# A change to a kernel

A Trainium2 kernel in raw Bass. Each change is traced through the code before it is run; then its result is given, and at the end why.

## The inputs

From the reference program:

~~~python
D_MODEL = 1024
BATCH = 1
SEQ = 256
DEPTH = 2
GRID_W = 64
CTX_LEN = 256
A_WIDTH = D_MODEL // 4
A_GROUPS = 4
A_GDIM = A_WIDTH // A_GROUPS
CHUNK = 128
B_HEAD_DIM = 64
B_HEADS = (D_MODEL // 2) // B_HEAD_DIM
B_KV_HEADS = B_HEADS // 4
B_WIDTH = B_HEADS * B_HEAD_DIM
WINDOW = 128
BLOCK = 128
C_V_DIM = 64
C_QK_DIM = C_V_DIM // 2
C_HEADS = (D_MODEL // 4) // C_V_DIM
C_WIDTH = C_HEADS * C_V_DIM
Q_BLOCK = 128
MIX_WIDTH = A_WIDTH + B_WIDTH + C_WIDTH
PROJ_SIZES = (2 * A_WIDTH, B_WIDTH, B_KV_HEADS * B_HEAD_DIM, B_KV_HEADS * B_HEAD_DIM,
              C_HEADS * 2 * C_QK_DIM, C_HEADS * 2 * C_QK_DIM, C_WIDTH)
PROJ_WIDTH = sum(PROJ_SIZES)
D_FF = 256 * ((8 * D_MODEL // 3 + 255) // 256)
CONV_W = 3
ROPE_BASE = 10000.0
EPS = 1e-6
N_MIXERS = 2
N_HEADS = 8
KV_HEADS = 2
GROUP = N_HEADS // KV_HEADS
HEAD_DIM = D_MODEL // N_HEADS
Q_DIM = N_HEADS * HEAD_DIM
KV_DIM = KV_HEADS * HEAD_DIM
AXIS_DIM = HEAD_DIM // 2
AXIS_PAIRS = AXIS_DIM // 2
D_FF_2 = 2816
def setup_inputs(seed=0):
    out = dict(first_inputs(seed))
    for name, value in second_inputs(seed + 1).items():
        if name != "x":
            out[name + "_2"] = value
    return out
def setup_inputs(seed=0):
    import zlib
    import numpy as np
    out = dict(_drawn_inputs(seed))
    spreads = {}
    factors = {'b_ada': 3.798,
     'norm1_g': 8.0,
     'norm2_g': 8.0,
     'a_bs': 8.0,
     'b_qnorm': 8.0,
     'b_knorm': 8.0,
     'b_sink': 8.0,
     'c_qnorm': 8.0,
     'c_knorm': 8.0,
     'c_lam': 8.0,
     'c_subln': 56.928,
     'conv_b': 8.0,
     'g_pre_mix_2': 3.428,
     'g_post_mix_2': 21.528,
     'g_post_ffn_2': 23.712,
     'g_q_2': 21.843,
     'g_k_2': 23.475,
     'b_pool_2': 64.0,
     'pool_scale_2': 29.264,
     'conv_b_2': 28.447,
     'b_mod_2': 3.312,
     'g_pre_ffn_2': 7.162}
    for name, (base, spread) in spreads.items():
        noise = np.random.default_rng([zlib.crc32(name.encode()), seed]).standard_normal(out[name].shape)
        drawn = base * np.exp(spread * noise) if base else spread * noise
        out[name] = __import__('jax').numpy.asarray(drawn.astype(out[name].dtype))
    for name, factor in factors.items():
        out[name] = (out[name] * factor).astype(out[name].dtype)
    return out
~~~

## The kernel

This version passes the check below. Parts that the changes do not touch are left out, as marked.

~~~python
import math
from contextlib import ExitStack
import numpy as np
import concourse.bass as bass
from concourse import mybir
F32, F32R, BF16 = mybir.dt.float32, mybir.dt.float32r, mybir.dt.bfloat16
ALU = mybir.AluOpType
ACT = mybir.ActivationFunctionType
AX = mybir.AxisListType
P = 128
D = 1024
KT = D // P
# ... lines 13 to 16 left out
NLAYER = 4
IS_L = [True, True, False, False]
TN = [512, 512, 512, 256]
TT = [512, 256, 256, 256]
# ... lines 21 to 28 left out
BASE = [sum(LAYER_BLOCKS[:l]) for l in range(NLAYER + 1)]
# ... lines 30 to 32 left out
TPROJ = [17, 16, 12, 8]
LAYER_TILES = [TPROJ[l] + NOUT[l] + NUP + KT for l in range(NLAYER)]
TBASE = [sum(LAYER_TILES[:l]) for l in range(NLAYER + 1)]
# ... lines 36 to 40 left out
L_QK = ["ck0", "ck1", "cq0", "cq1", "bk", "bq0", "bq1", "bq2", "bq3"]
S_PROJ = ["k0", "k1"] + [f"q{h}" for h in range(8)] + ["v0", "v1"]
S_QK = ["k0", "k1"] + [f"q{h}" for h in range(8)]
# ... lines 44 to 81 left out
def qk_kind(l, name):
    if IS_L[l]:
        kind = name[0]
        isk = name[1] == "k"
        return kind, (2 if kind == "b" else 4), (4 if isk else TT[l] // P), name[:2]
    return "s", 1, (4 if name[0] == "k" else 2), ("gk" if name[0] == "k" else "gq")
def stat_cols(l):
# ... lines 89 to 91 left out
    for n in names:
        kind, nh, nt, _ = qk_kind(l, n)
# ... lines 94 to 98 left out
def build(nc, A):
    ctx = ExitStack()
    with ctx:
# ... lines 102 to 177 left out
        SM = sb("SM", [P, 576], at=w0 + 87808)
# ... lines 179 to 188 left out
        banks = [ctx.enter_context(nc.psum_tensor(f"B{i}", [P, 512], F32)) for i in range(8)]
        GB, MODP, STAT, RB = banks[4], banks[5], banks[6], banks[7]
# ... lines 191 to 193 left out
        tab_in = [sem(f"tab_in{l}") for l in range(NLAYER)]
        raw_ready = [sem(f"raw_ready{s}") for s in range(4)]
        hi_done, lo_done, blk_used, drained = sem("hi_done"), sem("lo_done"), sem("blk_used"), sem("drained")
# ... lines 197 to 210 left out
        qsq, qstat, qrs, qrr, qre, qrb, qnorm, qrot, qrope, chain = (
            sem("qsq"), sem("qstat"), sem("qrs"), sem("qrr"), sem("qre"), sem("qrb"), sem("qnorm"), sem("qrot"),
            sem("qrope"), sem("chain"))
# ... lines 214 to 224 left out
        def vec(l, name, k=0, n=1):
            c = VCOL[l, name] + k
            return VEC[:, c:c + n]
# ... lines 228 to 252 left out
        def proj_tokens(l, name):
            if l == 0:
                return 512
            if IS_L[l]:
                return 512 if name[:2] in ("bk", "ck", "bv", "cv") else 256
            return 512 if name[0] in "kv" else 256
# ... lines 259 to 261 left out
        qk_names = [L_QK, L_QK, S_QK]
# ... lines 263 to 272 left out
        def qk_tile(l, q):
            return SQK[:, q, :] if not IS_L[l] else QC[q][:] if q < 4 else QKB[:, q - 4, :]
# ... lines 275 to 296 left out
        OB = {"c": banks[6], "b": banks[7]}
# ... lines 298 to 303 left out
        def proj_tiles(l):
            names, out, b = proj_names[l], [], 0
            while b < len(names):
# ... lines 307 to 312 left out
                nq = proj_tokens(l, name) // P
                per = 512 // (P * blocks)
                for q in range(0, nq, per):
                    out.append(dict(b=b, name=name, blocks=blocks, qs=list(range(q, q + per)), last=q + per == nq))
                b += blocks
            assert len(out) == TPROJ[l]
# ... lines 319 to 329 stand in the diff
                    + [("c", h, banks[6 + h]) for h in range(nq // 2)])
        STEPS = [None, None, {4 * j + 8: [j] for j in range(4)}]
        MIXES = [mixes(0), mixes(1)]
        NMIX = [len(MIXES[0]), len(MIXES[1]), 4]
        assert mt_base == [0, NMIX[0], NMIX[0] + NMIX[1]]
        def mix_out(l, j, T):
            kind, k, bank = MIXES[l][j]
            if kind == "b":
                return T[:, 2:6, P * k:P * k + P], bank[:].rearrange("p (a b) -> p a b", b=P)
            return T[:, 6:8, 256 * k:256 * k + 256], bank[:].rearrange("p (a t) -> p a t", a=2)
        OUT_BANKS = [[2, 3, 0, 1], [2, 3, 0, 1], [0, 1, 2, 3]]
        norm_count = [8 * sum(w[0] == "n" for _, w in ROUNDS[:r]) for r in range(len(ROUNDS))]
# ... lines 342 to 359 left out
        def _(sp):
            sp.dma_start(CST[:], A["cst"]).then_inc(cst_in, 16)
            sp.dma_start(VEC[:], A["vec"]).then_inc(vec_in, 16)
# ... lines 363 to 370 left out
            def stack(l, q):
                t = proj_tokens(l, L_QK[q])
                sp.wait_ge(qc_lo, 4 * l + q + 1)
                if q == 3:
                    for k in range(2):
                        sp.wait_ge(stacked[k], 256 * (l + 1))
                to, low = (SCK, (0, 0, 1, 1)) if q < 2 else (SCQ, (0, 1, 0, 1))
                for m in range(4):
                    for r in range(4):
                        part = QCL[q] if low[r] else QCH[q % 2]
                        sp.dma_start(to[32 * r:32 * r + 32, 4 * (q % 2) + m, 0:t].bitcast(F32),
                                     part[32 * m:32 * m + 32, 0:t].bitcast(F32)).then_inc(stacked[q], 16)
            for l in range(NLAYER):
                if l < 3:
                    base = sum(NPROJ[:l])
                    if l == 0:
                        for c in range(4):
                            sp.dma_start(MW[:, 2 * c:2 * c + 2].rearrange("p a b c -> p (a b c)"),
                                         A["wmod0"][P * c:P * c + P, :]).then_inc(mw_ready[c], 16)
                            if c in (1, 3):
                                for s in ([0] if c == 1 else [1, 2, 3]):
                                    load(0, s, A["wproj"][s * P:s * P + P, :], 8)
                    for b in range(4 if l == 0 else 0, NPROJ[l]):
                        load((BASE[l] + b) // 4, b % 4, A["wproj"][(base + b) * P:(base + b) * P + P, :], 8)
                    for m in range(8):
                        load((OUT0[l] + m) // 4, m % 4, A["wout"][(8 * l + m) * P:(8 * l + m) * P + P, :], 8)
                        if IS_L[l] and 1 <= m <= 4:
                            stack(l, m - 1)
                else:
                    for s in range(4):
                        load(BASE[l] // 4, s, A["wpool"][P * s:P * s + P, :], 4)
                with sp.Fori(0, NUP // 4, 1) as i:
                    for s in range(4):
                        load(UP0[l] // 4 + i, s, A["wup"][bass.ds((NUP * l + 4 * i + s) * P, P), :], 8)
                with sp.Fori(0, KT, 1) as m:
# ... lines 406 to 414 left out
        def _(gp):
            gp.dma_start(LP[:].rearrange("p a b c -> p (a b c)"), A["lam"]).then_inc(lam_in, 16)
            def unit(g, kt):
                u, row = unit_index(g, kt), (8 * (g - 1) + kt) * P
                if unit_before(u) is not None:
# ... lines 420 to 426 left out
            def weigh(g):
# ... lines 428 to 432 left out
                for n in range(16):
                    win = WIN[g][n % 2][:]
                    gp.wait_ge(win_ready[n % 2], 16 * (8 * w + n // 2 + 1))
                    for v, r in enumerate(WEIGHED[g]):
# ... lines 437 to 439 left out
                        if n < 2:
                            gp.tensor_scalar(acc, win, c, None, ALU.mult).then_inc(weighed, 1)
# ... lines 442 to 444 left out
                        gp.tensor_scalar(WTMP[g], win, c, None, ALU.mult).then_inc(w_mul, 1)
# ... lines 446 to 450 left out
            def tables(l):
                if l:
                    gp.wait_ge(blk_used, BASE[l])
                if IS_L[l]:
                    gp.dma_start(TAB[:], A["tab_l"]).then_inc(tab_in[l], 16)
                    gp.dma_start(WST[:].rearrange("p a b -> p (a b)"), A["ws"][P * l:P * l + P, :]).then_inc(
                        tab_in[l], 16)
                    gp.dma_start(BS[:].rearrange("p a b -> p (a b)"), A["bs"][P * l:P * l + P, :]).then_inc(
                        tab_in[l], 16)
                elif l == 2:
                    gp.dma_start(TAB[:, 0:640], A["tab_s"]).then_inc(tab_in[l], 16)
                else:
                    gp.dma_start(CNT[:].rearrange("p a b -> p (a b)"), A["cnt"]).then_inc(tab_in[l], 16)
            def spread(l, q):
                col, _, _ = scols[l]
                _, nh, nt, _ = qk_kind(l, qk_names[l][q])
                c = 120 + col[qk_names[l][q]]
# ... lines 468 to 471 left out
                gp.tensor_copy(RE[:, q % 2, 0:nt * P].rearrange("p (a b) -> p a b", b=P // nh),
                               SM[:, c:c + nt * nh].unsqueeze(2).broadcast_to((P, nt * nh, P // nh))
                               ).then_inc(qre, 1)
            def proj(l):
                for i in range(NSLOT[l]):
                    if l == 2 and i == 3:
# ... lines 478 to 484 stand in the diff
            gp.wait_ge(mw_ready[3], 16)
            tables(0)
            unit(1, 0)
            unit(1, 1)
# ... lines 489 to 528 left out
        def _(act):
            act_f = nc.scalar.activation
            def hi_split(n4, s, kts):
# ... lines 532 to 534 left out
                act_f(WH[s][:, 0:kts, :], RAW[s][:, 0:kts, :], ACT.Copy).then_inc(hi_done, 1)
# ... lines 536 to 538 left out
            def row_out(g):
# ... lines 540 to 547 left out
                act_f(ROW[:], GB[:], ACT.Copy).then_inc(gb_ev, 1)
            def first_squares(kt):
# ... lines 550 to 553 left out
                act_f(SQ[:, kt % 2, :] if kt else ACC[:], X[:, kt, :], ACT.Square).then_inc(acc_sq, 1)
            def late_squares(key, c):
                l, which = key
                r = ROUND[key]
                if which[0] == "p":
                    act.wait_ge(drained, TBASE[l] + 2 * c + 2)
# ... lines 560 to 564 left out
                act_f(SQ[:, c % 2, :].rearrange("p (a b) -> p a b", b=256), src, ACT.Square).then_inc(sq_ready, 2)
            def roots(key):
                l, which = key
                r = ROUND[key]
                nt = (TN[l] if which == "n1" else TT[l]) // P
# ... lines 570 to 572 left out
                act_f(RS[:, 0:nt], STAT[:, 0:nt], ACT.Sqrt, scale=1.0 / D, bias=epsc).then_inc(rs_ready, 1)
            def norm_hi(key):
# ... lines 575 to 582 left out
                for kt in range(KT):
                    act.wait_ge(nt_ready, base + kt + 1)
                    for s in range(segs[t]):
                        if key == (3, "n1"):
                            act_f(PW[0][:, kt, 8:264], NORM[t][:, kt % 4, :], ACT.Identity, bias=mod(l, part, kt, 0))
                        out = HG[:, kt, :] if key == (3, "n1") else HH[:, kt, 256 * s:256 * s + 256]
                        ins = act_f(out, NORM[t][:, kt % 4, 256 * s:256 * s + 256],
# ... lines 590 to 603 left out
            def warm(func):
                act_f(WARM[:, warmed[0]:warmed[0] + 1], epsc, func)
                warmed[0] += 1
            def tile_squares(l, which, m, a, bank):
# ... lines 608 to 614 left out
                if not IS_L[l]:
                    act_f(out, bank[:, 0:t], ACT.Square).then_inc(acc_sq, 1)
                    return
                act.wait_ge(drained, (TOUT0[l] if which == "out" else TDOWN0[l]) + m + 1)
                if isinstance(m, int):
                    act_f(out, X[:, m, 0:t], ACT.Square).then_inc(acc_sq, 1)
                else:
                    act_f(SQ[:, a:a + 1, 0:t], X[:, bass.ds(m, 1), 0:t], ACT.Square).then_inc(acc_sq, 1)
            warmed = [0]
            def proj(l):
                col, _, _ = scols[l]
                nq = total([9, 9, 10], l)
# ... lines 627 to 635 stand in the diff
                    if IS_L[l] and q == 2:
                        act.wait_ge(av_sq, 2 * l + 2)
                        act_f(SM[:, 104:104 + TT[l] // 32], SM[:, 240:240 + TT[l] // 32], ACT.Sqrt, scale=1.0 / 64,
                              bias=epsc).then_inc(av_rs, 1)
                    if i < TPROJ[l]:
                        T = TILES[l][i]
                        name, n, bank = T["name"], BASE[l] + T["b"], banks[i % 3]
                        t = proj_tokens(l, name)
                        if T["last"]:
                            act.wait_ge(blk_used, n + T["blocks"])
                        else:
                            part += 1
                            act.wait_ge(tile_mm, part)
                        if name in qk_names[l]:
# ... lines 650 to 656 stand in the diff
                            to = {"bv": VV, "av0": AV, "v0": SV}[name]
                            nqs, w = len(T["qs"]), P * T["blocks"]
# ... lines 659 to 665 stand in the diff
                        c, w = col[name], nh * nt
                        act.wait_ge(qstat, nq + root + 1)
                        act_f(SM[:, c:c + w], STAT[:, c:c + w], ACT.Sqrt, scale=1.0 / {"b": 64, "c": 32, "s": P}[kind],
                              bias=epsc).then_inc(qrs, 1)
                    if i < TPROJ[l] and TILES[l][i]["last"]:
# ... lines 671 to 674 left out
                    if IS_L[l] and i == 5:
                        act.wait_ge(tab_in[l], 48)
                        for k in range(3):
                            src = ident if k == 0 else TAB[:, LT[f"mask{k - 1}"]:LT[f"mask{k - 1}"] + P]
                            ins = act_f(BFC[:, k, :], src, ACT.Copy)
                        ins.then_inc(bfc, 1)
            def copy_pt(l, i, nk):
# ... lines 682 to 684 left out
                act_f(PTS[:, i % 2, 0:nk], banks[2 + i % 2][:, 0:nk], ACT.Copy).then_inc(pt_ev, 1)
            def weave(l):
                S, nq = SLOTS[l], TT[l] // P
                ub, ib = total(NUNIT, l), total(NITEM, l)
                def exps(s):
                    nk = s["keys"][1] - s["keys"][0]
                    for m in range(2):
# ... lines 692 to 696 left out
                        act_f(PB[:, u % 4, 0:nk], SB[u % 4][:, 0:nk], ACT.Exp, bias=SM[:, 320 + s["at"] + m:321 + s["at"] + m],
                              scale=-1.0, accum_out=SM[:, 384 + s["at"] + m:385 + s["at"] + m]).then_inc(p_done, 1)
                    if s["kind"] == "b" and s["last"]:
                        g = s["qt"]
                        act.wait_ge(sink_in, g + 1 + (4 if l else 0))
                        act_f(SM[:, 8 * g:8 * g + 8], SM[:, 8 * g:8 * g + 8], ACT.Exp).then_inc(sink_exp, 1)
                def gated_hi(b):
                    act.wait_ge(amul, 2 * l + b + 1)
                    act_f(HH[:, b, 0:TT[l]], AU[:, b, 0:TT[l]], ACT.Copy).then_inc(a_hi, 1)
                def mean_roots():
                    act.wait_ge(c_sq, total([4, 2], l) + nq)
                    act_f(SM[:, 544:544 + 4 * nq], SM[:, 528:528 + 4 * nq], ACT.Sqrt, scale=1.0 / 64,
                          bias=epsc).then_inc(c_rs, 1)
                def mix_hi(j):
                    out, src = mix_out(l, j, HH)
                    act.wait_ge(mt_mm, mt_base[l] + j + 1)
                    if MIXES[l][j][0] == "c":
                        ins = act_f(out, src, ACT.Copy, scale=LAM[:, l, 3:4])
                    else:
                        ins = act_f(out, src, ACT.Copy)
# ... lines 717 to 731 left out
            def attention(l):
                its = ITEMS[l]
                ub, ib = total(NUNIT, l), total(NITEM, l)
                def exps(it):
# ... lines 736 to 739 left out
                    act_f(PB[:, u % 4, :], SBANK[u % 3][:], ACT.Exp, bias=SM[:, 320 + u:321 + u], scale=-1.0,
                          accum_out=SM[:, 384 + u:385 + u]).then_inc(p_done, 1)
                def mix_hi(j):
                    qt, c, n, m = mix_groups(l)[j]
                    act.wait_ge(mt_mm, mt_base[l] + j + 1)
                    act_f(HH[:, m:m + n, P * qt:P * qt + P], banks[5][:].rearrange("p (a b) -> p a b", b=P),
                          ACT.Copy).then_inc(m_hi, 1)
# ... lines 747 to 753 left out
            def w_out(l):
                for m in range(NOUT[l]):
                    n = OUT0[l] + m
                    bank = banks[OUT_BANKS[l][m % 4]]
                    if m == 6:
                        warm(ACT.Sqrt)
                    if not IS_L[l]:
                        act.wait_ge(blk_used, n + 1)
                        tile_squares(l, "out", m, m % 2, bank)
                        act_f(YB[:, m, :], bank[:, 0:256], ACT.Copy, scale=DER[:, 2, m, 0:1]).then_inc(drained, 1)
                    if m < 6:
                        ahead(n)
                    if IS_L[l]:
                        tile_squares(l, "out", m, m % 2, bank)
            def w_up(l):
                t = TT[l]
                def body(i, last):
                    for j in range(2):
# ... lines 772 to 781 left out
                        act_f(yg, banks[s0][:, 0:t], ACT.Identity, scale=g_w(1), bias=cbg).then_inc(affine, 1)
                        split(n4, s0, last)
                        act.wait_ge(drained, TUP0[l] + 4 * i + s0 + 1)
                        act_f(yg, yg, ACT.Silu).then_inc(silu_done, 1)
                        act.wait_ge(blk_used, 4 * n4 + s0 + 2)
                        if IS_L[l]:
# ... lines 788 to 791 left out
                            act_f(yv, banks[s0 + 1][:, 0:t], ACT.Identity, scale=v_w, bias=cbv).then_inc(affine, 1)
# ... lines 793 to 795 left out
                        else:
                            act.wait_ge(drained, TUP0[l] + 4 * i + s0 + 2)
                        mid = MIDH[t][:, pair, :] if isinstance(i, int) else MIDH[t][:, bass.ds(pair, 1), :]
                        act_f(mid, yv if isinstance(i, int) else Y[:, 2 * j + 1:2 * j + 2, 0:t], ACT.Copy).then_inc(
# ... lines 800 to 804 left out
            def w_down(l):
                def body(i, last):
                    if last:
                        warm(ACT.Sqrt)
                    for a in range(2):
                        for s in range(4):
                            n4 = DOWN0[l] // 4 + 2 * i + a
                            act.wait_ge(blk_used, 4 * n4 + s + 1)
                            if s == 3 and not IS_L[l]:
# ... lines 814 to 820 left out
                                act_f(yb, src, ACT.Copy, scale=gate).then_inc(drained, 1)
# ... lines 822 to 833 left out
            act_f(CV[:, 0:4 * KT], CV[:, 0:4 * KT], ACT.Silu).then_inc(cv_ready, 1)
            for l in range(2):
                act.wait_ge(lam_dots, l + 1)
                act_f(LAM[:, l, 0:2], LAM[:, l, 0:2], ACT.Exp).then_inc(lam_exp, 1)
# ... lines 838 to 842 left out
            for l in range(NLAYER):
# ... lines 844 to 851 left out
                else:
                    act.wait_ge(gw_used, unit_index(10, 3) + 1)
                    for g in range(4):
                        act.wait_ge(pooled, g + 1)
                        act_f(HH[:, 2 * g:2 * g + 2, 0:256], HG[:, 2 * g:2 * g + 2, :], ACT.Copy).then_inc(pool_hi, 1)
# ... lines 857 to 868 left out
        def _(dve):
# ... lines 870 to 889 left out
            def derive(l, slot):
                if slot < 2:
                    g = vec(l, "g1" if slot == 0 else "g2", 0, KT).unsqueeze(2).broadcast_to((P, KT, 2))
                    s0 = 48 * l + (8 if slot == 0 else 32)
                    ins = v.scalar_tensor_tensor(out=DER[:, slot], in0=MOD[:, s0:s0 + KT, :], scalar=1.0, in1=g,
                                                 op0=ALU.add, op1=ALU.mult)
                else:
                    g = vec(l, "p1" if slot == 2 else "p2", 0, KT).unsqueeze(2).broadcast_to((P, KT, 2))
                    s0 = 48 * l + (16 if slot == 2 else 40)
                    ins = v.tensor_tensor(DER[:, slot], MOD[:, s0:s0 + KT, :], g, ALU.mult)
                link(ins)
            def roots(r, nt):
                dve.wait_ge(rs_ready, r + 1)
                v.reciprocal(RR[:, 0:nt], RS[:, 0:nt]).then_inc(rr_ready, 1)
                dve.wait_ge(rb_ready, r + 1)
            def norm(key):
# ... lines 906 to 908 left out
                if key in TURNED:
                    mod_apply(TURNED[key], 1)
                    for slot in {(2, "n2"): (1, 3), (3, "n1"): (2,), (3, "n2"): (1, 3)}[key]:
                        derive(l, slot)
                if r:
                    roots(r, t // P)
                if which[0] == "p":
                    base = 8 * POST[key]
                    def post(c):
# ... lines 918 to 920 left out
                        if key == (3, "p1"):
                            for e in range(2):
                                ins = v.scalar_tensor_tensor(out=out[:, e, :], in0=YB[:, 2 * c + e, :],
                                                             scalar=DER[:, 2, 2 * c + e, 0:1], in1=RB[:, 0:256],
                                                             op0=ALU.mult, op1=ALU.mult)
                        else:
                            ins = v.tensor_tensor(out, YB[:, 2 * c:2 * c + 2, :],
                                                  RB[:, 0:256].unsqueeze(1).broadcast_to((P, 2, 256)), ALU.mult)
# ... lines 929 to 941 left out
                slot, part = (0, 0) if which == "n1" else (1, 3)
# ... lines 943 to 955 left out
                for kt in range(KT):
                    if kt >= 4:
                        dve.wait_ge(nh_ready if key == (3, "n1") else nl_ready, base + kt - 3)
                    for s in range(segs[t]):
                        cols = slice(256 * s, 256 * s + 256)
                        ins = v.scalar_tensor_tensor(out=NORM[t][:, kt % 4, cols], in0=X[:, kt, cols],
                                                     scalar=DER[:, slot, kt, s:s + 1], in1=RB[:, cols],
                                                     op0=ALU.mult, op1=ALU.mult)
# ... lines 964 to 970 left out
            def proj(l):
                names = qk_names[l]
                nq = total([9, 9, 10], l)
                col, _, _ = scols[l]
                def v_squares():
                    n = TT[l] // P
                    dve.wait_ge(drained, TBASE[l] + QS[l])
                    v.tensor_tensor(AVS[:, 0:n, :], AV[:, 0:n, :], AV[:, 0:n, :], ALU.mult).then_inc(av_sq, 1)
# ... lines 979 to 981 left out
                def v_means():
# ... lines 983 to 986 left out
                    v.tensor_tensor(o, o, SM[:, 224:224 + 4 * n].unsqueeze(2).broadcast_to((P, 4 * n, 64)),
                                    ALU.mult).then_inc(vn_ready, 1)
                def rope(q):
                    kind = qk_kind(l, names[q])[0]
                    tab, cc, ss = {"b": (LT, "c64", "s64"), "c": (LT, "c32", "s32"), "s": (ST, "c128", "s128")}[kind]
                    dve.wait_ge(qrot, nq + q + 1)
                    x = qk_tile(l, q)[:, 0:256]
                    v.tensor_tensor(NT[:, q % 2, 0:256], banks[3][:, 0:256], TAB[:, tab[ss]:tab[ss] + 256], ALU.mult)
# ... lines 995 to 1017 stand in the diff
                        dve.wait_ge(qrs, nq + root + 1)
                        v.reciprocal(SM[:, 120 + c:120 + c + nh * nt], SM[:, c:c + nh * nt]).then_inc(qrr, 1)
                    if IS_L[l] and i - QS[l] in (1, 3):
                        v_squares() if i - QS[l] == 1 else v_means()
                    if i < TPROJ[l] and TILES[l][i]["last"]:
# ... lines 1023 to 1026 left out
            def weave(l):
                S, nq = SLOTS[l], TT[l] // P
                ub, ib, gbs = total(NUNIT, l), total(NITEM, l), total(NGROUP, l)
                def minima(s):
# ... lines 1031 to 1039 left out
                    if s["kind"] == "b":
# ... lines 1041 to 1043 left out
                        if s["last"]:
                            dve.wait_ge(nm_done, ub + s["u"] + 2)
                            g = s["qt"]
                            v.tensor_tensor(SM[:, 8 * g:8 * g + 8], SM[:, 314 + at:322 + at], vec(l, "sink", 0, 8),
                                            ALU.add).then_inc(sink_in, 1)
                def combine(s):
# ... lines 1050 to 1053 left out
                    link(v.scalar_tensor_tensor(out=SM[:, 465 + at:466 + at], in0=SM[:, 384 + at:385 + at],
                                                scalar=SM[:, 465 + at:466 + at], in1=LAM[:, l, 2:3], op0=ALU.mult,
                                                op1=ALU.mult))
                    v.scalar_tensor_tensor(out=PB[:, u % 4, 0:nk], in0=PB[:, (u + 1) % 4, 0:nk],
                                           scalar=SM[:, 465 + at:466 + at], in1=PB[:, u % 4, 0:nk], op0=ALU.mult,
                                           op1=ALU.add).then_inc(pd_done, 1)
                def group(s):
                    qt, bank = s["qt"], OB[s["kind"]]
                    dve.wait_ge(pv_mm, ib + s["n"][-1] + 1)
                    if s["kind"] == "b":
# ... lines 1064 to 1068 left out
                        v.tensor_tensor(OT[:, qt, 0:512].rearrange("p (h c) -> p h c", c=64),
                                        bank[:, 0:512].rearrange("p (h c) -> p h c", c=64),
                                        SM[:, 64 + 8 * k:72 + 8 * k].unsqueeze(2).broadcast_to((P, 8, 64)),
                                        ALU.mult).then_inc(group_out, 1)
                        return
                    u0 = s["at"] - 6
                    v.tensor_tensor(OT[:, qt, 512:768].rearrange("p (h c) -> p h c", c=64),
                                    bank[:, 0:256].rearrange("p (h c) -> p h c", c=64),
                                    SM[:, 464 + u0:472 + u0:2].unsqueeze(2).broadcast_to((P, 4, 64)),
                                    ALU.mult).then_inc(group_out, 1)
# ... lines 1079 to 1081 left out
                    link(v.tensor_tensor(NT[:, 0, 0:256], OT[:, qt, 512:768], OT[:, qt, 512:768], ALU.mult))
# ... lines 1083 to 1085 left out
                def means():
                    dve.wait_ge(c_rs, l + 1)
                    link(v.reciprocal(SM[:, 560:560 + 4 * nq], SM[:, 544:544 + 4 * nq]))
                    for h in range(nq // 2):
                        o = OT[:, 2 * h:2 * h + 2, 512:768].rearrange("p a (h c) -> p a h c", c=64)
                        r = SM[:, 560 + 8 * h:568 + 8 * h].rearrange("p (a h) -> p a h", a=2)
                        v.tensor_tensor(o, o, r.unsqueeze(3).broadcast_to((P, 2, 4, 64)), ALU.mult).then_inc(
                            ot_ready, 1)
                def gated(b):
# ... lines 1095 to 1099 left out
                    v.tensor_tensor(AU[:, b, 0:t], AU[:, b, 0:t], NT[:, b, 0:t], ALU.mult).then_inc(amul, 1)
# ... lines 1101 to 1104 left out
                def mix_lo(j):
# ... lines 1106 to 1108 left out
                    if MIXES[l][j][0] == "c":
                        ins = v.scalar_tensor_tensor(out=out, in0=src, scalar=LAM[:, l, 3:4], in1=hi, op0=ALU.mult,
# ... lines 1111 to 1135 left out
            def attention(l):
# ... lines 1137 to 1142 left out
                def group(it):
# ... lines 1144 to 1147 left out
                    v.tensor_tensor(SOT[:, qt, c:c + 512].rearrange("p (h c) -> p h c", c=P),
                                    OBANK[g % 2][:, 0:512].rearrange("p (h c) -> p h c", c=P),
                                    SM[:, 464 + u0:468 + u0].unsqueeze(2).broadcast_to((P, 4, P)),
                                    ALU.mult).then_inc(group_out, 1)
# ... lines 1152 to 1165 left out
            def residual(l, part, m, bank):
# ... lines 1167 to 1175 left out
                ins.then_inc(drained, 1)
# ... lines 1177 to 1193 left out
            def w_up(l):
# ... lines 1195 to 1198 left out
                def body(i, last):
                    for j in range(2):
# ... lines 1201 to 1208 left out
                        def taps(which):
# ... lines 1210 to 1212 left out
                            v.scalar_tensor_tensor(out=y[:, :, 1:256], in0=b[:, :, 0:255], scalar=w(0, which),
                                                   in1=y[:, :, 1:256], op0=ALU.mult, op1=ALU.add).then_inc(tap0, 1)
                            dve.wait_ge(tap0, affine_base(l) + per * pair + which + 1)
                            v.scalar_tensor_tensor(out=y[:, :, 0:255], in0=b[:, :, 1:256], scalar=w(2, which),
                                                   in1=y[:, :, 0:255], op0=ALU.mult, op1=ALU.add).then_inc(drained, 1)
# ... lines 1218 to 1220 left out
                        if IS_L[l]:
                            taps(1)
                            dve.wait_ge(silu_done, pg + 1)
                            dve.wait_ge(drained, TUP0[l] + 4 * i + s0 + 2)
                            v.tensor_tensor(yv, yv, yg, ALU.mult).then_inc(prod, 1)
                        else:
                            dve.wait_ge(silu_done, pg + 1)
                            dve.wait_ge(blk_used, 4 * n4 + s0 + 2)
                            v.tensor_tensor(yv, banks[s0 + 1][:, 0:t], yg, ALU.mult).then_inc(drained, 1)
# ... lines 1230 to 1239 left out
            def weigh(n):
# ... lines 1241 to 1244 left out
                if n % 16 < 2:
                    v.tensor_scalar(acc, WINV[n % 6][:], c, None, ALU.mult).then_inc(weighed_v, 1)
# ... lines 1247 to 1277 left out
            def pool(l):
# ... lines 1279 to 1286 left out
                dve.wait_ge(tab_in[3], 16)
# ... lines 1288 to 1304 left out
                for o in range(KT):
                    dve.wait_ge(blk_used, BASE[3] + o // 2 + 1)
                    v.tensor_scalar(YB[:, o, :], banks[o % 4][:, 0:256], vec(3, "bpool", o), vec(3, "pscale", o),
                                    ALU.add, ALU.mult).then_inc(drained, 1)
# ... lines 1309 to 1319 left out
            for l in range(2):
# ... lines 1321 to 1326 left out
                v.tensor_scalar(LAM[:, l, 3:4], vec(l, "subln"), 1.0 - LAM_INIT[l], None, ALU.mult).then_inc(
# ... lines 1328 to 1357 left out
        def _(pe):
# ... lines 1359 to 1370 left out
            def products_tok(s, blocks, bank, qs):
                w = P * blocks
                for j, q in enumerate(qs):
                    cols = slice(P * q, P * q + P)
                    out = bank[:, w * j:w * j + w].rearrange("p (a b) -> p a b", b=P)
# ... lines 1376 to 1426 left out
            def norm_sums(key):
                l, which = key
                r = ROUND[key]
                nt = (TN[l] if which == "n1" else TT[l]) // P
# ... lines 1431 to 1440 left out
                for q in range(nt):
                    ins = nc.tensor.transpose(RB[:, P * q:P * q + P], RR[:, q:q + 1].broadcast_to((P, P)), ident)
# ... lines 1443 to 1451 left out
            def proj(l):
                names = qk_names[l]
                base = norm_count[ROUND[l, "n1"]]
                col, _, _ = scols[l]
                nq = total([9, 9, 10], l)
                def sums(q):
                    kind, nh, nt, _ = qk_kind(l, names[q])
# ... lines 1459 to 1462 left out
                    for t in range(nt):
# ... lines 1464 to 1466 left out
                def spread(q):
                    pe.wait_ge(qre, nq + q + 1)
                    if q:
                        pe.wait_ge(qnorm, nq + q)
                    for t in range(qk_kind(l, names[q])[2]):
                        ins = nc.tensor.transpose(RB[:, P * t:P * t + P], RE[:, q % 2, P * t:P * t + P], ident)
                    ins.then_inc(qrb, 1)
# ... lines 1474 to 1480 stand in the diff
                       stop=True).then_inc(qrot, 1)
                for i in range(NSLOT[l]):
                    if i < TPROJ[l]:
                        T = TILES[l][i]
                        n, bank = BASE[l] + T["b"], banks[i % 3]
                        pe.wait_ge(lo_done, n + T["blocks"])
                        if i >= 3:
                            pe.wait_ge(drained, TBASE[l] + i - 2)
                        if T["qs"] is None:
                            ins = products(n % 4, 8, bank, proj_tokens(l, T["name"]),
                                           ready=(nl_ready, base) if i == 0 else None)
                        else:
                            ins = products_tok(n % 4, T["blocks"], bank, T["qs"])
                        if T["last"]:
# ... lines 1495 to 1503 stand in the diff
                        mod_unit(1 + i // 8, i % 8)
                    if l == 2 and i in (2, 4, 7):
# ... lines 1506 to 1515 stand in the diff
                if i >= 2:
                    pe.wait_ge(pt_ev, total(NITEM, l) + i - 1)
                for k in range(nk // P):
                    ins = nc.tensor.transpose(banks[2 + i % 2][:, P * k:P * k + P], PB[:, u % 4, P * k:P * k + P], ident)
                ins.then_inc(pt_mm, 1)
            def weave(l):
                S, nq = SLOTS[l], TT[l] // P
                ub, ib, gbs = total(NUNIT, l), total(NITEM, l), total(NGROUP, l)
                qb = total([9, 9, 10], l)
# ... lines 1525 to 1572 left out
                def mix(j):
                    kind, k, bank = MIXES[l][j]
                    if kind == "b":
                        pe.wait_ge(group_out, gbs + 2 * k + 2)
                        pe.wait_ge(p_done, ub + (len(S) - 1 if bank in (banks[0], banks[1]) else len(S)) * 2)
                        for a in range(4):
                            ins = nc.tensor.transpose(bank[:, P * a:P * a + P], OT[:, k, P * a:P * a + P], ident)
                    else:
                        pe.wait_ge(group_out, gbs + 2 * nq)
                        pe.wait_ge(ot_ready, total([2, 1], l) + k + 1)
                        for q in range(2):
                            for a in range(2):
                                c = 512 + P * a
                                ins = nc.tensor.transpose(bank[:, 256 * a + P * q:256 * a + P * q + P],
                                                          OT[:, 2 * k + q, c:c + P], ident)
                    ins.then_inc(mt_mm, 1)
                pe.wait_ge(vn_ready, l + 1)
                pe.wait_ge(qrs, qb + 9)
                gated_mix(0)
                pe.wait_ge(drained, TBASE[l] + TPROJ[l])
                for q in range(4):
# ... lines 1594 to 1600 stand in the diff
                    if j < len(S):
                        scores(S[j])
                    if j >= 3:
                        values(S[j - 3])
# ... lines 1605 to 1619 left out
                for m in range(2):
                    out_part(l, m, [2, 3, 4, 5])
            def attention(l):
                its = ITEMS[l]
# ... lines 1624 to 1630 stand in the diff
                        pe.wait_ge(p_done, ub + u - 2)
                    mm(SBANK[u % 3][:], SQK[:, it["q"], P * it["qt"]:P * it["qt"] + P], SQK[:, it["k"], :], start=True,
                       stop=True).then_inc(sc_mm, 1)
                def values(it):
# ... lines 1635 to 1671 left out
            def w_out(l):
# ... lines 1673 to 1677 left out
                for m in range(8):
                    n = OUT0[l] + m
                    pe.wait_ge(lo_done, n + 1)
                    if m >= 4:
                        pe.wait_ge(drained, TOUT0[l] + m - 3)
# ... lines 1683 to 1689 left out
            def w_up(l):
                t = TT[l]
                def body(i, last):
                    n4 = UP0[l] // 4 + i
                    for s in range(4):
                        pe.wait_ge(lo_done, 4 * n4 + s + 1)
                        pe.wait_ge(drained, TUP0[l] + 4 * i + s - 3)
# ... lines 1697 to 1701 left out
            def w_down(l):
                t = TT[l]
                def body(i, last):
                    for a in range(2):
                        n4 = DOWN0[l] // 4 + 2 * i + a
                        pe.wait_ge(drained, TDOWN0[l] + 2 * i + a - 1)
# ... lines 1708 to 1730 left out
            for l in range(NLAYER):
# ... lines 1732 to 1737 left out
                else:
                    base = norm_count[ROUND[3, "n1"]]
                    for b in range(4):
                        pe.wait_ge(lo_done, BASE[3] + b + 1)
                        pe.wait_ge(nl_ready, base + 2 * b + 2)
                        for e in range(2):
                            o = 2 * b + e
                            if o >= 4:
                                pe.wait_ge(drained, TBASE[3] + o - 3)
# ... lines 1747 to 1869 left out
~~~

## The check

Each version is built for the chip and then run in the instruction-level simulator with its race detector on. The run must end, and the outputs must be finite and agree with the reference within bounds. A version can fail by a data race, a semaphore race, a deadlock, NaN or inf, wrong values, a read of memory that it has not written, or a refusal by the build. The simulator fills memory that was never written with NaN and refuses most reads of bytes that still belong to an earlier tile.

## Change 1, to the kernel above

~~~diff
--- before.py
+++ after.py
@@ -319,11 +319,11 @@
             return out
         TILES = [proj_tiles(l) for l in range(3)]
         QS = [next(i for i, T in enumerate(TILES[l]) if T["name"] == qk_names[l][0]) for l in range(3)]
-        NSLOT = [max(TPROJ[l], QS[l] + len(qk_names[l]) + 4) for l in range(3)]
+        NSLOT = [max(TPROJ[l], QS[l] + len(qk_names[l]) + 2) for l in range(3)]
         PART0 = [sum(not T["last"] for m in range(l) for T in TILES[m]) for l in range(3)]
         def lagged(l, slot):
             nqk, slot = len(qk_names[l]), slot - QS[l]
-            return [q if 0 <= q < nqk else None for q in (slot - 1, slot - 3, slot - 4)]
+            return [q if 0 <= q < nqk else None for q in (slot - 1, slot - 2)]
         def mixes(l):
             nq = TT[l] // P
             return ([("b", qt, banks[(0, 1, 4)[qt] if qt < nq - 1 else 5]) for qt in range(nq)]
@@ -478,7 +478,7 @@
                         unit(7, 7)
                     if l == 0 and i < 14:
                         unit(1 + (i + 2) // 8, (i + 2) % 8)
-                    root, _, _ = lagged(l, i)
+                    root, _ = lagged(l, i)
                     if root is not None:
                         spread(l, root)
             gp.wait_ge(cst_in, 32)
@@ -627,9 +627,9 @@
                 part = PART0[l]
                 for i in range(NSLOT[l]):
                     q = i - QS[l]
-                    if IS_L[l] and 0 <= q - 5 < 4:
-                        k, t = q - 5, proj_tokens(l, L_QK[q - 5])
-                        act.wait_ge(qrope, nq + k + 1)
+                    if IS_L[l] and 0 <= q - 3 < 4:
+                        k, t = q - 3, proj_tokens(l, L_QK[q - 3])
+                        act.wait_ge(qnorm, nq + k + 1)
                         if l or k >= 2:
                             act.wait_ge(stacked[(k + 2) % 4], 256 * (l + (k >= 2)))
                         act_f(QCH[k % 2][:, 0:t], QC[k][:, 0:t], ACT.Copy).then_inc(qc_hi, 1)
@@ -650,7 +650,8 @@
                             if nq + q >= 2:
                                 act.wait_ge(qstat, nq + q - 1)
                             act_f(SQ[:, q % 2, 0:t], bank[:, 0:t], ACT.Square).then_inc(qsq, 1)
-                            act_f(qk_tile(l, q)[:, 0:t], bank[:, 0:t], ACT.Copy).then_inc(drained, 1)
+                            act_f(qk_tile(l, q)[:, 0:t], bank[:, 0:t], ACT.Copy, scale=vec(l, qk_kind(l, name)[3])
+                                  ).then_inc(drained, 1)
                         elif name[:2] == "au":
                             act_f(AU[:, int(name[2]), 0:t], bank[:, 0:t], ACT.Gelu_apprx_tanh).then_inc(drained, 1)
                         else:
@@ -659,7 +660,7 @@
                             act_f(to[:, T["qs"][0]:T["qs"][0] + nqs, :],
                                   bank[:, 0:nqs * w].rearrange("p (a b) -> p a b", b=w),
                                   ACT.Gelu_apprx_tanh if name == "av0" else ACT.Copy).then_inc(drained, 1)
-                    root, _, _ = lagged(l, i)
+                    root, _ = lagged(l, i)
                     if root is not None:
                         name = qk_names[l][root]
                         kind, nh, nt, _ = qk_kind(l, name)
@@ -995,23 +996,23 @@
                     link(v.tensor_tensor(x, x, TAB[:, tab[cc]:tab[cc] + 256], ALU.mult))
                     v.tensor_tensor(x, x, NT[:, q % 2, 0:256], ALU.add).then_inc(qrope, 1)
                 for i in range(NSLOT[l]):
-                    root, norm_q, rot = lagged(l, i)
-                    k = i - QS[l] - 5
+                    root, norm_q = lagged(l, i)
+                    k = i - QS[l] - 3
                     if IS_L[l] and 0 <= k < 4:
                         t = proj_tokens(l, L_QK[k])
                         dve.wait_ge(qc_hi, 4 * l + k + 1)
                         v.tensor_tensor(QCL[k][:, 0:t], QC[k][:, 0:t], QCH[k % 2][:, 0:t].bitcast(F32),
                                         ALU.subtract).then_inc(qc_lo, 1)
                     if norm_q is not None:
-                        _, _, nt, gain = qk_kind(l, names[norm_q])
+                        nt = qk_kind(l, names[norm_q])[2]
                         dve.wait_ge(qrb, nq + norm_q + 1)
+                        dve.wait_ge(qrope, nq + norm_q + 1)
                         x = qk_tile(l, norm_q)[:, 0:nt * P]
-                        v.scalar_tensor_tensor(out=x, in0=x, scalar=vec(l, gain), in1=RB[:, 0:nt * P], op0=ALU.mult,
-                                               op1=ALU.mult).then_inc(qnorm, 1)
-                    if rot is not None:
-                        if rot == 0:
+                        v.tensor_tensor(x, x, RB[:, 0:nt * P], ALU.mult).then_inc(qnorm, 1)
+                    if root is not None:
+                        if root == 0:
                             dve.wait_ge(tab_in[l], 48 if IS_L[l] else 16)
-                        rope(rot)
+                        rope(root)
                     if root is not None:
                         _, nh, nt, _ = qk_kind(l, names[root])
                         c = col[names[root]]
@@ -1474,7 +1475,7 @@
                 def rotate(q):
                     kind = qk_kind(l, names[q])[0]
                     c = {"b": LT["perm64"], "c": LT["perm32"], "s": ST["perm128"]}[kind]
-                    pe.wait_ge(qnorm, nq + q + 1)
+                    pe.wait_ge(drained, TBASE[l] + QS[l] + q + 1)
                     if q:
                         pe.wait_ge(qrope, nq + q)
                     mm(banks[3][:, 0:256], TAB[:, c:c + P], qk_tile(l, q)[:, 0:256], start=True,
@@ -1495,9 +1496,12 @@
                             ins.then_inc(blk_used, T["blocks"])
                         else:
                             ins.then_inc(tile_mm, 1)
-                    root, spr, rot = lagged(l, i)
+                    root, spr = lagged(l, i)
                     if root is not None:
                         sums(root)
+                        if root == 0:
+                            pe.wait_ge(tab_in[l], 48 if IS_L[l] else 16)
+                        rotate(root)
                     if (l, i) in ((0, 9), (1, 3), (1, 8), (2, 10)):
                         mod_turn({(0, 9): 1, (1, 3): 4, (1, 8): 5, (2, 10): 7}[l, i])
                     if l == 0 and i < 16:
@@ -1506,10 +1510,6 @@
                         mod_unit(7, {2: 5, 4: 6, 7: 7}[i])
                     if spr is not None:
                         spread(spr)
-                    if rot is not None:
-                        if rot == 0:
-                            pe.wait_ge(tab_in[l], 48 if IS_L[l] else 16)
-                        rotate(rot)
                 if l == 0:
                     mod_turn(2)
             def turn(l, i, u, nk):
@@ -1594,7 +1594,7 @@
                     pe.wait_ge(stacked[q], 256 * (l + 1))
                 for j in range(len(S) + 3):
                     if j == 1:
-                        pe.wait_ge(qrope, qb + 9)
+                        pe.wait_ge(qnorm, qb + 9)
                         gated_mix(1)
                         pe.wait_ge(bfc, l + 1)
                         pe.wait_ge(mod_add, (3, 6)[l])
@@ -1624,7 +1624,7 @@
                 ub, ib, gbs = total(NUNIT, l), total(NITEM, l), total(NGROUP, l)
                 nq = total([9, 9, 10], l)
                 pe.wait_ge(drained, TBASE[l] + TPROJ[l])
-                pe.wait_ge(qrope, nq + len(qk_names[l]))
+                pe.wait_ge(qnorm, nq + len(qk_names[l]))
                 def scores(it):
                     u = it["n"]
                     if u >= 3:
~~~

### Trace

1. Inventory. NSLOT tail +4 becomes +2. lagged returns (slot-1, slot-2). GpSimd unpacking changes. ACT makes QCH at slot QS+3+k after qnorm (was QS+5+k after qrope). ACT's copy into qk_tile takes the gain as scale. DVE: QCL at QS+3+k; norm(slot-2) waits qrb and qrope and multiplies by RB (bank 7); rope(slot-1). PE: rotate(root) into bank 3 follows sums and waits drained; spread is at slot-2. The final PE waits in weave and attention become qnorm.

2. Does rotating before normalising change the values? RB holds one factor per token and head (`broadcast_to((P, nt * nh, P // nh))`). perm64, perm32 and perm128 are named for widths that match the heads. The factor is constant over a rotated pair, so scaling commutes with `x*c + rot(x)*s`. The gain was applied before rotation and still is. The statistic comes from `ACT.Square` of the raw bank, without the gain. Columns 256:512 get gain and factor only, as before. The algebra closes.

3. Is the new scale operand legal and written? `vec(l, qk_kind(l, name)[3])` is a [P,1] SBUF slice, and the Trainium skill (ScalarE: Activation LUTs) allows a per-partition pointer scale. The names ck, cq, bk, bq, gk, gq are the gains DVE used before. DVE's derive reads VEC for DER, norm reads DER, and ACT waits nt_ready before proj, so VEC's arrival is ordered ahead of ACT.

4. Rotate's read and bank 3. One qk tile per slot gives q's drain as drained >= TBASE+QS+q+1, and rotate waits exactly that. `if q: pe.wait_ge(qrope, nq + q)` protects bank 3 from overwrite. DVE's rope waits qrot before touching x. For q=0, bank 3 belonged to the previous layer, whose drains fall below this count. Ordered.

5. Norm against rope. DVE slot s: norm(s-2) waits `qrope, nq + norm_q + 1`, completed by rope in slot s-1. The next spread waits qnorm for q-1, so RB is not overwritten early. QCH reads after qnorm; QCL reads after qc_hi, which is after qnorm. Final scores wait qnorm(9) or qnorm(10), which implies qrope. These accesses close.

6. Is there a loop inside the q pipeline? Take slot s relative to QS. PE spread(s-2) needs qre(s-2), from GpSimd after qrr(s-2), from DVE slot s-1. DVE slot s-1 needs qrb(s-3) and qrot(s-2), both from PE slot s-1, and qrs(s-2) from ACT slot s-1. ACT slot s-1 needs qnorm(s-4), from DVE slot s-2. Every edge points back or within one slot in order. The last norm q=8 falls in slot QS+10, and NSLOT is at least QS+11. Closed.

7. SP's part remains. ACT at k=2 waits `stacked[(k + 2) % 4], 256 * (l + (k >= 2))`, that is stacked[0] >= 256 for l=0. stack(0,0) issues 16 DMAs of 16 each, 256, but only in the wout loop at m=1, after `load((OUT0[l] + m) // 4, ...)` for m=0 and m=1. Can those loads issue before the wait?

8. RAW has four slots, and block n's load reuses block n-4's. L layers have 16 proj blocks: 2 au, 2 av, 9 qk, 3 bv/cv. Tile counts confirm it: 2 + 2 + 9 + 4 = 17 for l=0, and av taking one tile gives 16 for l=1. Load m=1 is block 17 and needs block 13 split out of RAW. WH also has four slots, so block 13 can be split by `ahead` only after block 9 is used, at the end of the ACT slot that handles block 9. The bodies of load and ahead are omitted; this follows from the four slots and from w_out's `ahead(n)` following `blk_used, n + 1`.

9. Which slot handles block 9? proj_names for L layers is omitted. v_squares waits `TBASE[l] + QS[l]` before reading AV, so av precedes qk. PE's weave waits `qrs, qb + 9`, runs gated_mix(0), and only then waits `drained, TBASE[l] + TPROJ[l]`. If qk tiles were last, their drains would already precede qrs(9) and that wait would do nothing. It has meaning if bv is last, as S_PROJ puts v0, v1 last. The likely order is au, av, qk, bv: QS=4 for l=0, QS=3 for l=1. The old NSLOT is then QS+13 = 17 and 16, exactly TPROJ.

10. Run l=0 with QS=4; slot i handles block i up to the bv blocks.
Before the change: k=2 is at slot 4+5+2=11. Slots up to 10 are done, block 10 is used, and splits reach block 14. Block 13 is out of RAW, load m=1 issues, stack(0,0) runs, and the wait is met.
After it: k=2 is at slot 4+3+2=9, at the slot's start. Slots up to 8 are done and splits reach block 12. SP issues load m=0 (needs 12) and stops at m=1 (needs 13). Splitting 13 stands at the end of ACT slot 9, behind the stacked[0] wait. SP waits for ACT and ACT waits for stack(0,0), which SP has not reached.

11. Could stack(0,0) be reached otherwise? Its call is only in this loop on SP, after load m=1 in program order, so no schedule reorders it. For l=1, QS=3 puts block i+1 in slot i; k=2 falls at slot 8 with block 8 used, the same cycle. If bv came first instead (first qk block 7), slot QS+4 would handle block 11, splits would reach 15, and the wait would close. The verdict depends on the order inferred in step 9.

12. Other places: the attention wait for l=2 covers q=9, whose norm is in slot 11, with NSLOT 12. rotate(0) waits tab_in at slot 1; GpSimd must anyway be in proj for spread(0), though where tables(2) stands is not printed. Nothing fails there on printed lines.

13. Weighing: arithmetic and data ordering close. The one fault found is the earlier QCH wait on stacked[0], which shuts ACT's split of block 13 behind SP's load of block 17. It is certain on every schedule if bv is last and absent if qk is last; the printed waits favour the former. The forecast is a hang in layer 0's projection.

Verdict before the run: it deadlocks (chance of passing: 38 in 100).

### Result

The version deadlocked.

~~~text
DeadlockException: Deadlock detected!
simulate(): machine quiescent with 7 timeline(s) still parked — deadlock:
  Core 0: SP waits for DVE, DVE waits for ACT, ACT waits for SP.
  The program has branches, so an instruction said to be still to come may never run.
  Core 0: SP is stuck at I-193 (DMACopy, kernel.py:370): lo_done (Sem114) is 13 and must be >= 14. DVE I-4508 (TensorTensor, kernel.py:879) would add 1, but comes 7 instructions after I-4496, where DVE is stuck; 194 more instructions would add to it.
  Core 0: DVE is stuck at I-4496 (TensorTensor, kernel.py:1004): qc_hi (Sem190) is 2 and must be >= 3. ACT I-1558 (Activation, kernel.py:635) would add 1, but ACT is stuck at it; 5 more instructions would add to it.
  Core 0: ACT is stuck at I-1558 (Activation, kernel.py:635): stacked0 (Sem193) is 0 and must be >= 256. SP I-195 (DMACopy, kernel.py:381) would add 16, but comes 1 instruction after I-193, where SP is stuck; 31 more instructions would add to it.
  Core 0: PE is stuck at I-7694 (EventSemaphore, just before kernel.py:1466): qsq (Sem175) is 5 and must be >= 6. ACT I-1561 (Activation, kernel.py:652) would add 1, but comes 2 instructions after I-1558, where ACT is stuck; 22 more instructions would add to it.
  Core 0: PL is stuck at I-912 (EventSemaphore, just before kernel.py:472): qrr (Sem178) is 4 and must be >= 5. DVE I-4506 (Reciprocal, kernel.py:1020) would add 1, but comes 6 instructions after I-4496, where DVE is stuck; 23 more instructions would add to it.
~~~

## Trying a fix

Step 10 found this: ACT, before its third QCH copy, wants stacked0 at 256; SP, before stack(0, 0), wants lo_done 14 and finds 13; DVE wants qc_hi 3. The `- 3` offsets must return to `- 5` on ACT and DVE; the `qnorm` wait stays.

~~~diff
--- before.py
+++ after.py
@@ -628,6 +628,6 @@
                 for i in range(NSLOT[l]):
                     q = i - QS[l]
-                    if IS_L[l] and 0 <= q - 3 < 4:
-                        k, t = q - 3, proj_tokens(l, L_QK[q - 3])
+                    if IS_L[l] and 0 <= q - 5 < 4:
+                        k, t = q - 5, proj_tokens(l, L_QK[q - 5])
                         act.wait_ge(qnorm, nq + k + 1)
                         if l or k >= 2:
@@ -998,5 +998,5 @@
                 for i in range(NSLOT[l]):
                     root, norm_q = lagged(l, i)
-                    k = i - QS[l] - 3
+                    k = i - QS[l] - 5
                     if IS_L[l] and 0 <= k < 4:
                         t = proj_tokens(l, L_QK[k])
~~~

ACT meets the stacked[0] wait two slots later, when splits through block 14 are likely done, so SP can pass lo_done 14 and run stack(0, 0). The last copy, k = 3, falls at QS + 8, inside the NSLOT of at least QS + 11. The copies still follow qnorm. The remaining risk is a hidden second fault: RB or bank 3 reused early in weave by an omitted helper, or the table wait that rotate(0) now meets sooner. Chance of passing: 85 in 100.

The patched version passed the check.

The run confirms that the cycle is gone and that nothing it hid stops the check; the patched version was not run on a chip. The patch cures the fault and gives up the two-slot-earlier `QCH` and `QCL` work; the earlier rotation stays. "must return to `- 5`" is too strong: by the same arithmetic an offset of 4 gives block 13 its split in time, though no run tested it and the arithmetic rests on the left-out bodies of `load` and `ahead`. The two hunks were run only together.

## Why change 1 failed

The deciding rule comes from the code: SP issues in program order, and each wait holds its engine, so a wait on `stacked[0]` may not stand before the split that SP's earlier loads need. In the passing kernel k=2 came at slot 11, so the work of slots up to 10 could bring lo_done to 15 without that wait. A chip would hang too; the Trainium skill (Debugging Trainium Hangs) names unsatisfiable semaphore waits as a cause (not run).

The trace in hindsight. Steps 8 to 10 decided it, and the message bears them out. It adds the DVE link that these steps left out, although the text of the fix credits that link to step 10. Step 10's "SP waits for ACT" is false as the direct link: SP waits on lo_done, which DVE adds, and DVE waits for ACT. Steps 8 and 9 rested on the left-out bodies of load and ahead and on the left-out `proj_names`; the counts in the message agree with QS=4 and the four-slot reuse in layer 0. The l=1 case in step 11 was not reached in the failing run. The patched version got through layer 1, but with the later copies, so it does not test that case.

To carry over. When a pipeline stage is moved to an earlier slot, recount every wait in it that another queue satisfies, and check that the queue's earlier loads in program order do not need work that stands after the moved wait.
